# Conditioned transformer block with attention, convolution, pooling, squared-ReLU MLP and closing norm

A Trainium2 kernel in raw Bass, and a series of changes to it. Each change is traced through the code, then its result is given.

The sync engine streams weight half-units into the four slots of `raw`. The scalar engine copies each to `hi`, the vector engine stores `raw - hi` in `lo`, and the tensor engine accumulates three products per tile in the two PSUM banks `G`. The counters `lo_done`, `w_used` and `evac_done` order slot and bank reuse, and `Turns` with `LAPS` works out the wait values inside hardware loops. In the MLP, groups 0 to 2 add their down projections into `acc`, and group 3 applies the gate and updates `resid`. Squares of `resid` are gathered in `sqsum` and summed by the tensor engine, which then broadcasts the reciprocal root of their mean into `BC`, and the scaled `resid` leaves in four DMAs ordered by `out_ready`.

## The inputs

The reference program's inputs, by name, type and shape:

~~~text
x: float32 [1, 256, 2048]
norm_gain: float32 [1, 2048]
w_in: float32 [1, 2048, 8192]
conv_w: float32 [1, 3, 1024]
q_norm_gain: float32 [1, 128]
k_norm_gain: float32 [1, 128]
conv_out_gain: float32 [1, 1024]
attn_out_gain: float32 [1, 1024]
w_out: float32 [1, 2048, 2048]
c_2: float32 [1, 2048]
ctx_2: float32 [1, 256, 2048]
c_ctx_2: float32 [2048]
norm_attn_w_2: float32 [1, 2048]
norm_mlp_w_2: float32 [1, 2048]
w_ada_2: float32 [1, 2048, 12288]
b_ada_2: float32 [1, 12288]
w_in_2: float32 [1, 2048, 2560]
attn_sink_2: float32 [1, 16]
pool_w_2: float32 [1, 4, 256, 256]
pool_scale_2: float32 [1, 1024]
w_out_2: float32 [1, 2048, 2048]
w_mlp_up_2: float32 [1, 2048, 8192]
w_mlp_down_2: float32 [1, 8192, 2048]
final_norm_w_2: float32 [2048]
~~~

## The kernel

This version passes the check below. Parts that the changes do not touch are left out, as marked.

~~~python
from contextlib import ExitStack, contextmanager
import numpy as np
import concourse.bass as bass
from concourse import mybir
ALU = mybir.AluOpType
ACT = mybir.ActivationFunctionType
AX = mybir.AxisListType
F32 = mybir.dt.float32
F32R = mybir.dt.float32r
BF16 = mybir.dt.bfloat16
P = 128
T = 256
D = 2048
KT = D // P
HALF = KT // 2 * P
EPS = 1e-6
HD1 = 128
HD2 = 64
HEADS = 8
CONV_TILES = 8
UNITS_IN, UNITS_OUT = 64, 16
UNITS_KV, UNITS_Q, UNITS_U = 8, 8, 8
MLP_GROUPS = 4
U_OUT1 = UNITS_IN
U_KV = U_OUT1 + UNITS_OUT
U_Q = U_KV + UNITS_KV
U_POOL = U_Q + UNITS_Q
U_OUT2 = U_POOL + UNITS_U
U_MLP = U_OUT2 + UNITS_OUT
UNITS = U_MLP + MLP_GROUPS * 2 * KT
RING = 4
WINDOWS = (2, 4, 8, 16)
PAD = 8
WIDE = 2 * T + 2
VEC = {}
# ... lines 36 to 41 left out
NVEC = _at
ADA_TILES = 96
SH_A, SC_A, G_A, SH_M, SC_M, G_M = range(0, ADA_TILES, KT)
SCALE_LOADS = {U_KV + 2: 1, U_KV + 3: 1, U_KV + 4: 1, U_KV + 5: 1, U_KV + 6: 1, U_KV + 7: 2,
               U_Q: 2, U_Q + 1: 2, U_Q + 2: 2, U_Q + 3: 1}
LAPS = {
    "act w_out": {"nt": 4, "nt_hi": 4, "sqs": 4, "sq_ready": 4, "hi_done": 8},
    "act q": {"p_turned": 4, "p_copied": 4, "hi_done": 4, "values": 2, "nt_hi": 2, "tile": 2, "es_ready": 2, "probs_ready": 8},
    "act up": {"relu_done": 2, "nt_hi": 2, "hi_done": 4},
    "act down": {"hi_done": 4},
    "act last down": {"hi_done": 4, "sqs": 2, "sq_ready": 2},
    "dve w_out": {"seq": 4, "nt_ready": 4, "lo_done": 8, "nt": 4, "inC": 4, "sqs": 4, "sq_added": 4},
    "dve q": {"p_turned": 4, "p_copied2": 4, "rot": 2, "seq": 14, "rope_done": 2, "qr_ready": 2, "nt": 2, "inB": 2, "scores": 8, "negmax_ready": 2, "lo_done": 4, "tile": 2, "probs_scaled": 8},
    "dve w_out_2": {"lo_done": 8, "sqs": 4, "sq_added": 4, "x_hi": 4, "inA": 4},
    "dve up": {"relu_done": 2, "seq": 2, "lo_done": 4, "nt": 2, "inB": 2},
    "dve down": {"seq": 2, "lo_done": 4},
    "dve gate down": {"seq": 4, "lo_done": 8, "gate_taken": 2},
    "dve last down": {"seq": 6, "lo_done": 4, "sqs": 2, "sq_added": 2},
}
class Turns:
    def __init__(self):
        self.base, self.i, self.per, self.local = {}, None, {}, {}
    def value(self, name, back=0):
        v = self.base.get(name, 0) + self.local.get(name, 0) - back
        if self.i is None or not self.per.get(name, 0):
            return v
        return self.i * self.per[name] + v
    def next(self, name, back=0):
        self.local[name] = self.local.get(name, 0) + 1
        return self.value(name, back)
    def _close(self):
        for name, n in self.local.items():
            self.base[name] = self.base.get(name, 0) + n
        self.local = {}
    @contextmanager
    def lap(self, eng, n, name):
        self._close()
        per = LAPS.get(name, {})
        with eng.Fori(0, n) as i:
            self.i, self.per = i, per
            yield i
        assert self.local == per, (name, self.local)
        for name, count in per.items():
            self.base[name] = self.base.get(name, 0) + n * count
        self.i, self.per, self.local = None, {}, {}
def program(nc, t_in, out):
    with ExitStack() as ctx:
        def sb(name, shape, dt=F32):
            return ctx.enter_context(nc.sbuf_tensor(name, shape, dt))
        def sem(name):
            return ctx.enter_context(nc.semaphore(name))
# ... lines 93 to 119 left out
        W = sb("W", [P, 4096])
# ... lines 121 to 139 left out
        with nc.sbuf_tensor("x_tok", [P, 2, D], F32) as x_tok, nc.sbuf_tensor("ctx_tok", [P, 2, D], F32) as ctx_tok:
            pass
        with nc.sbuf_tensor("mix1", [P, 4, 8, T], F32) as mix1:
            pass
        y_attn, z_attn, y_conv, z_conv = (mix1[:, i] for i in range(4))
        with nc.sbuf_tensor("actC", [P, KT, 2 * T], F32R) as actC:
            pass
        with nc.sbuf_tensor("blk2", [P, 8192], F32) as blk2:
# ... lines 148 to 160 left out
        G = [ctx.enter_context(nc.psum_tensor(f"G{i}", [P, 512], F32)) for i in range(2)]
        ADA = ctx.enter_context(nc.psum_tensor("ADA", [P, 512], F32))
        M = ctx.enter_context(nc.psum_tensor("M", [P, 512], F32))
        S = [ctx.enter_context(nc.psum_tensor(f"S{i}", [P, 512], F32)) for i in range(4)]
        BC = M[:, 0:T]
        SUMS = S[1][:, 3 * P:3 * P + 4]
        ROT = M[:, T:2 * T]
        PART = S[0][:, 3 * P:3 * P + 4]
        CTX_BC = S[3][:, T:2 * T]
        ORDER = (0, 2, 1, 3)
# ... lines 171 to 218 left out
        def _(sp):
            stream, ada_w = t_in["stream"], t_in["w_ada"]
            def place(n):
                unit, half = n // 2, n % 2
                if U_Q <= unit < U_OUT2:
                    s = (unit - U_Q) // 2
                    unit = U_Q + s if (unit - U_Q) % 2 == 0 else U_POOL + 2 * (3 - s // 2) + s % 2
                return 2 * unit + half
            def weight(slot, n, first=False):
                row = place(n) if isinstance(n, int) else sp.snap(n)
                if not first:
                    free = n - 3 if isinstance(n, int) else sp.snap(n - 3)
                    sp.wait_ge(lo_done, free)
                src = stream[row] if isinstance(row, int) else stream[bass.ds(row, 1)].rearrange("a p n -> (a p) n")
                sp.dma_start(raw[:, slot, :], src).then_inc(raw_full[slot], 16)
            sp.dma_start(x_tok[:], t_in["x_tok"]).then_inc(tok_in, 16)
            for dst, name in ((vec, "vec"), (ident, "ident"), (ones, "ones")):
                sp.dma_start(dst[:], t_in[name]).then_inc(small_in, 16)
            sp.dma_start(maskb[:], t_in["masks"]).then_inc(small_in, 16)
            sp.dma_start(resid[:], t_in["xT"]).then_inc(resid_in, 16)
            for s in range(RING):
                weight(s, s, first=True)
            sp.dma_start(ctx_tok[:], t_in["ctx_tok"]).then_inc(ctxtok_in, 16)
            def ada_load(row, slot, event=None, value=0):
                if event is not None:
                    sp.wait_ge(event, value)
                sp.dma_start(ada_raw[:, slot].rearrange("p k n -> p (k n)"), ada_w[row]).then_inc(ada_full[slot], 16)
            for n in range(RING, 2 * RING):
                weight(n % RING, n)
# ... lines 248 to 259 left out
            for u in range(U_KV, U_OUT2):
# ... lines 261 to 264 left out
                weight((2 * u + 1) % RING, 2 * u + 9)
            def weights(first, last):
                with sp.Fori(0, 2 * (last - first) // RING) as i:
                    for j in range(RING):
                        weight(j, i * RING + 2 * first + 8 + j)
            def gate_load(k):
                m, g = divmod(k, 4)
                src = ada_w[5 * KT:6 * KT].rearrange("(n m) p (g c) -> m g p n c", m=4, g=4)[m, g]
                if k > 1:
                    sp.wait_ge(gate_taken, 1 * (k - 1))
                sp.dma_start(ada_raw[:, k % 2], src).then_inc(gate_full[k % 2], 16)
            at = U_OUT2
            for g in range(2):
                weights(at, U_MLP + 2 * KT * g + KT)
                if g == 0:
                    sp.wait_ge(pool_ready, 4)
                    gate_load(0)
                for i in range(8):
                    if 8 * g + i + 1 < KT:
                        gate_load(8 * g + i + 1)
                    at = U_MLP + 2 * KT * g + KT + 2 * i
                    for n in range(2 * at + 8, 2 * at + 12):
                        weight(n % RING, n)
                at += 2
            weights(at, UNITS - 4)
            for i in range(4):
                sp.wait_ge(out_ready, i + 1)
                sp.dma_start(out[:, 4 * i:4 * i + 4, :], resid[:, 4 * i:4 * i + 4, :]).then_inc(out_sent, 16)
            sp.wait_ge(out_sent, 64)
        def one(i, add=0):
            return slice(i + add, i + add + 1) if isinstance(i, int) else bass.ds(i + add if add else i, 1)
        class At:
            def __init__(self, base, per=0, i=0):
                self.base, self.per, self.i = base, per, i
            def unit(self, j, add=0, times=1):
                v = (self.base + j) * times + add
                return v if isinstance(self.i, int) and not self.i else self.i * (self.per * times) + v
            def loads(self, j, half):
                v = self.base // 2 + 2 + (2 * j + half) // 4
                return v if isinstance(self.i, int) and not self.i else self.i * (self.per // 2) + v
        @block.gpsimd
        def _(pool):
            pool.memset(neg_half[:], -0.5).then_inc(const_ready, 1)
            pool.memset(ms[:], 1.0).then_inc(const_ready, 1)
            pool.memset(ss[:], 0.0).then_inc(const_ready, 1)
            for t in range(2):
                pool.memset(sqsum[:, t * P:(t + 1) * P], 0.0).then_inc(sq_added, 1)
            pool.wait_ge(sq_added, 2)
            pool.memset(W[:, 2816:2818], 0.0).then_inc(const_ready, 1)
            pool.memset(cpad[:], 0.0).then_inc(const_ready, 1)
            pool.wait_ge(const_ready, 5)
            def power(n):
                pool.wait_ge(ms_ready, n)
                pool.tensor_tensor(rr[:], ms[:], neg_half[:], ALU.pow).then_inc(rstd_ready, 1)
            with pool.Fori(0, 12) as i:
                power(i + 1)
            pool.wait_ge(inB, 16)
            for s in range(4):
                pool.dma_start(ctx_raw[:, s], t_in["ctxT"][:, s]).then_inc(ctx_full[s], 16)
            with pool.Fori(0, 3) as i:
                for s in range(4):
                    pool.wait_ge(inC, i * 4 + s + 1)
                    pool.dma_start(ctx_raw[:, s:s + 1], t_in["ctxT"][:, bass.ds(i * 4 + 4 + s, 1)]).then_inc(ctx_full[s], 16)
            power(13)
            pool.wait_ge(w_used, 2 * U_KV + 8)
            pool.dma_start(inv_count, t_in["inv_count"]).then_inc(blk2_in, 16)
            pool.dma_start(rope, t_in["rope"]).then_inc(blk2_in, 16)
            pool.dma_start(rot, t_in["rot"]).then_inc(blk2_in, 16)
            pool.dma_start(sinks, t_in["sinks"]).then_inc(blk2_in, 16)
            pool.memset(upad2, 0.0).then_inc(sink_ready, 1)
            pool.wait_ge(ada_used, 2 * KT + KT)
            pool.dma_start(pool_w, t_in["pool_w"]).then_inc(pool_in, 16)
            pool.wait_ge(w_used, 2 * U_OUT2 + 2)
            pool.memset(gate_part, 0.0).then_inc(gate_zero, 1)
            power(14)
            pool.memset(acc, 0.0).then_inc(acc_zero, 1)
            power(15)
        @block.tensor
        def _(pe):
            turn = Turns()
            def half_unit(at, j, half, x, ready=None, ready_base=0, extra=0):
                slot = (2 * j + half) % RING
                pe.wait_ge(lo_done, at.unit(j, 1 + half, 2))
                if half == 0 and not (isinstance(at.i, int) and at.base + j < 2):
                    pe.wait_ge(evac_done, at.unit(j, -1))
                bank, wide = G[j % 2][:, 0:T], G[j % 2][:, 0:T + extra]
                for n in range(KT // 2):
# ... lines 352 to 357 left out
                    m = pe.matmul(bank, hi[:, slot, cols], x[:, k, T + extra:2 * T + extra], start=False, stop=(k == KT - 1),
                                  skip_group_check=True)
                m.then_inc(w_used, 1)
            def unit(at, j, x, ready=None, ready_base=0, ada=None):
                half_unit(at, j, 0, x, ready, ready_base)
                if ada is not None:
                    if ada % KT == 0 and ada > 0:
                        ada_turn()
                    else:
                        ada_rows(ada)
                half_unit(at, j, 1, x, ready, ready_base)
                if ada is not None and ada % KT == 0 and ada > 0:
                    ada_rows(ada)
            def pair_unit(at, j, x, ready=None, ready_base=0):
                pe.wait_ge(lo_done, at.unit(j, 2, 2))
                pe.wait_ge(evac_done, at.unit(j, -1))
                bank = G[j % 2]
                for k in range(KT):
                    slot, n = (2 * j + k // 8) % RING, k % 8
                    if ready is not None:
                        pe.wait_ge(ready, ready_base + k + 1)
                    cols = slice(n * P, (n + 1) * P)
                    pe.matmul(bank[:], hi[:, slot, cols], x[:, k, :], start=(k == 0), stop=False, skip_group_check=True)
                    m = pe.matmul(bank[:, 0:T], lo[:, slot, cols], x[:, k, 0:T], start=False, stop=(k == KT - 1),
                                  skip_group_check=True)
                    if n == 7:
                        m.then_inc(w_used, 1)
            def ada_rows(n):
                block, k = divmod(n, KT)
                if n == 0:
                    pe.wait_ge(c_ready, 2)
                elif k == 0:
                    pe.wait_ge(ada_added, block)
                slot, load = (0, n + 1) if n < 2 * KT else (n % 2, 2 * KT + (n - 2 * KT) // 2 + 1)
                pe.wait_ge(ada_full[slot], 16 * load)
                for g in range(4):
                    m = pe.matmul(ADA[32 * g:32 * g + 32, :], cpad[:, 4 * (k % 4) + g, 6 - 2 * (k // 4):38 - 2 * (k // 4)], ada_raw[:, slot, g, :],
                                  start=(k == 0), stop=(k == KT - 1), tile_position=(0, 32 * g), skip_group_check=True)
                m.then_inc(ada_used, 1)
# ... lines 397 to 402 left out
            def part_sums(n):
# ... lines 404 to 409 left out
                x.then_inc(part_summed, 1)
            def token_sums(tiles, wait_sq=True):
                if wait_sq:
                    pe.wait_ge(sq_ready, turn.next("sq"))
                n = turn.next("sum", 1)
                if not (isinstance(n, int) and n == 0):
                    pe.wait_ge(sum_taken, n)
                for c, x in enumerate(tiles):
                    m = pe.matmul(SUMS[:, c:c + 1], x, ones[:, 0:1], start=(c == 0), stop=(c == len(tiles) - 1),
                                  skip_group_check=True)
                m.then_inc(sum_ready, 1)
            def broadcast(dst=BC):
                pe.wait_ge(diag_ready, turn.next("norm"))
                pe.matmul(dst, ones[:], diag, start=True, stop=True, skip_group_check=True).then_inc(bc_ready, 1)
            def head_scores():
                pe.wait_ge(qk_ready, turn.next("head"))
# ... lines 426 to 432 left out
            def head_turn():
                pe.wait_ge(probs_scaled, turn.value("head"))
                for n in range(3):
                    m = pe.transpose(S[1][:, n * P:(n + 1) * P], P1[:, n * P:(n + 1) * P], ident[:])
                m.then_inc(p_turned, 1)
# ... lines 438 to 503 left out
            broadcast()
            def out_tiles(n, ks, ready=False):
                at, bank = At(U_OUT1), G[n % 2][:, 0:T]
                for k in ks:
# ... lines 508 to 515 left out
            for n in range(2):
                pe.wait_ge(lo_done, 2 * (U_OUT1 + n) + 1)
                pe.wait_ge(evac_done, U_OUT1 + n - 1)
                m = out_tiles(n, range(8), n == 0)
                if n == 0:
                    m.then_inc(w_used, 1)
            for n in range(2):
                pe.wait_ge(lo_done, 2 * (U_OUT1 + n) + 2)
                out_tiles(n, range(8, KT - 1), n == 0)
            out_tiles(0, (KT - 1,), True).then_inc(w_used, 2)
            out_tiles(1, (KT - 1,)).then_inc(w_used, 1)
            for n in range(2, UNITS_OUT):
                unit(At(U_OUT1), n, actB)
                if n == 5:
                    part_sums(7)
            def total_sums(n):
                pe.wait_ge(sq_added, 2 + 16 * n)
                turn.base["sq"] = turn.value("sq") + 16
                token_sums(ssum, wait_sq=False)
            def turn_values(y, evacuated, copied):
                pe.wait_ge(evac_done, evacuated)
                pe.wait_ge(v_copied, copied)
                pe.transpose(S[2][:, 0:P], y[:, 0:P], ident[:])
                pe.transpose(S[2][:, P:T], y[:, P:T], ident[:]).then_inc(v_turned, 1)
            def rotate(y, evacuated):
                pe.wait_ge(evac_done, evacuated)
                n = turn.next("rot", 1)
                if not (isinstance(n, int) and n == 0):
# ... lines 544 to 584 left out
            def tile_turn():
                for c in ORDER:
                    pe.wait_ge(probs_scaled, turn.next("scaled"))
                    for k in range(4):
                        m = pe.transpose(S[c][:, k * P:(k + 1) * P], probs[:, c, k * P:(k + 1) * P], ident[:])
                    m.then_inc(p_turned, 1)
            def tile_values(s):
                n = turn.next("values")
                pe.wait_ge(p_copied, n * 2 + HEADS)
                pe.wait_ge(p_copied2, n * 2)
                pe.wait_ge(inB, n + (KT - 1))
                pe.wait_ge(rope_done, turn.value("rot"))
                for k in range(4):
                    v = V2 if k < 2 else Vc
                    for h in range(2):
                        g = 128 * s + 64 * h
                        m = pe.matmul(M[64 * h:64 * h + 64, 0:T], v[:, k % 2, g:g + 64], turned[:, h, k, :],
                                      start=(k == 0), stop=(k == 3), tile_position=(0, 64 * h), skip_group_check=True)
                m.then_inc(head_ready, 1)
            def mix(i):
                pe.wait_ge(pooled_ready, i + 1)
                if i == 0:
                    pe.wait_ge(pool_in, 16)
                    pe.wait_ge(ada_added, 2 + 1)
                else:
                    pe.wait_ge(inP, 2 * i)
                for m in range(2):
                    for k in range(2):
                        x = pe.matmul(ADA[:, m * T:(m + 1) * T], pool_w[:, 3 - i, k, m * P:(m + 1) * P], pooled[:, k, :],
                                      start=(m == 0 and k == 0), stop=(m == 1 and k == 1), skip_group_check=True)
                x.then_inc(pool_ready, 1)
            def tiles_of(bank, ks, first=False, last=False):
                for k in ks:
                    if k < 8:
                        pe.wait_ge(inB, KT + (8 if k == 7 else 7))
                    else:
                        pe.wait_ge(inP, 2 * (3 - (k - 8) // 2) + k % 2 + 1)
                    slot, cols = k // 8, slice(k % 8 * P, (k % 8 + 1) * P)
                    pe.matmul(bank, hi[:, slot, cols], actB[:, k, 0:T], start=(first and k == ks[0]), stop=False, skip_group_check=True)
                    pe.matmul(bank, lo[:, slot, cols], actB[:, k, 0:T], start=False, stop=False, skip_group_check=True)
                    m = pe.matmul(bank, hi[:, slot, cols], actB[:, k, T:2 * T], start=False, stop=(last and k == ks[-1]),
                                  skip_group_check=True)
                return m
            turn.base["scaled"] = HEADS
            at = At(U_Q)
            for s in range(8):
                unit(at, 2 * s, actA)
                if s == 0:
                    turn_values(y2[:, 1], U_KV + 8, 11)
                if s == 3:
                    ada_turn()
                if s in (4, 5, 7):
                    mix(min(s - 4, 2))
# ... lines 638 to 640 left out
                rotate(y2[:, s % 2], U_Q + 2 * s + 1)
                if s < 3:
                    ada_rows(2 * KT + 7 + 4 * s)
                if s < 2:
                    ada_rows(2 * KT + 8 + 4 * s)
                half_unit(at, 2 * s + 1, 0, actA)
                if s:
                    tile_values((s - 1) % 2)
                else:
                    pe.wait_ge(v_copied, 12)
                tile_scores(s % 2)
                half_unit(at, 2 * s + 1, 1, actA)
                if s < 2:
                    ada_rows(2 * KT + 9 + 4 * s)
                    ada_rows(2 * KT + 10 + 4 * s)
            at, bank = At(U_OUT2), G[0][:, 0:T]
            pe.wait_ge(lo_done, at.unit(0, 2, 2))
            pe.wait_ge(evac_done, U_OUT2 - 1)
            tiles_of(bank, (0, 1, 2, 3, 4, 5, 6, 14, 15, 12, 13), first=True)
            tile_turn()
            tiles_of(bank, (10, 11))
            mix(3)
            tile_values(1)
            tiles_of(bank, (7,)).then_inc(w_used, 1)
            tiles_of(bank, (8, 9), last=True).then_inc(w_used, 1)
            unit(at, 1, actB)
            with turn.lap(pe, (UNITS_OUT - 2) // 2, "pe w_out_2") as i:
                for j in range(2):
                    unit(At(U_OUT2 + 2, 2, i), j, actB)
            def up_unit(at, j):
                half_unit(at, j, 0, actU, extra=2)
                half_unit(at, j, 1, actU, extra=2)
            def up_units(laps, base):
                with turn.lap(pe, laps, "pe mlp") as i:
                    for j in range(2):
                        up_unit(At(base, 2, i), j)
            def pair_units(laps, base, x):
                with turn.lap(pe, laps, "pe mlp") as i:
                    for j in range(2):
                        pair_unit(At(base, 2, i), j, x)
            def gate_sums():
# ... lines 682 to 689 left out
                    gate_sums()
                if g == 0:
                    at = At(base)
                    pe.wait_ge(shift_ready, 1)
                    half_unit(at, 0, 0, actU, inA, 2 * KT, extra=2)
                    total_sums(2)
                    half_unit(at, 0, 1, actU, inA, 2 * KT, extra=2)
                    broadcast()
                    up_unit(at, 1)
                    up_units(7, base + 2)
                else:
                    up_units(8, base)
                pair_unit(At(base + KT), 0, actB, inB, KT * (1 + g) + 8)
                pair_unit(At(base + KT), 1, actB)
                pair_units(7, base + KT + 2, actB)
            pe.wait_ge(sq_added, 1 + 16 * 3)
            pe.wait_ge(sum_taken, turn.next("sum", 1))
            for c in range(2):
                pe.matmul(SUMS[:, c:c + 1], ssum[c], ones[:, 0:1], start=(c == 0), stop=False, skip_group_check=True)
            pe.wait_ge(sq_ready, 2 * HEADS + CONV_TILES + 48)
            for c in range(2):
                m = pe.matmul(SUMS[:, c:c + 1], ss1[c], ones[:, 0:1], start=False, stop=(c == 1), skip_group_check=True)
            m.then_inc(sum_ready, 1)
            broadcast()
        @block.scalar
        def _(act):
            turn = Turns()
            def own(event):
                act.wait_ge(event, turn.next(event.name))
            def copy(dst, src):
                return act.activation(dst, src, ACT.Copy)
            def split(at, j, half=1):
                slot = (2 * j + half) % RING
                act.wait_ge(raw_full[slot], at.loads(j, half) * 16)
                act.wait_ge(w_used, at.unit(j, 1 + half, 2))
                copy(hi[:, slot], raw[:, slot]).then_inc(hi_done, 1)
                own(hi_done)
            def evacuated(at, j):
                act.wait_ge(evac_done, at.unit(j, 1))
            def evacuate(at, j, dst, func=ACT.Copy):
                act.wait_ge(w_used, at.unit(j, 2, 2))
                if not (isinstance(at.i, int) and at.base + j < 1):
                    act.wait_ge(evac_done, at.unit(j))
                act.activation(dst, G[j % 2][:, 0:T], func).then_inc(evac_done, 1)
                evacuated(at, j)
            def ada_copy(block):
                act.wait_ge(ada_used, (block + 1) * KT)
                copy(adas, ADA[:]).then_inc(ada_copied, 1)
                own(ada_copied)
            def high(dst, src):
                act.wait_ge(nt_ready, turn.next("nt"))
                copy(dst, src).then_inc(nt_hi, 1)
                own(nt_hi)
            def part_load(n, row):
                act.wait_ge(ada_taken, n)
                src = t_in["w_ada"][row] if isinstance(row, int) else t_in["w_ada"][bass.ds(row, 1)].rearrange("a p n -> (a p) n")
                act.dma_start(ada_raw[:, 1].rearrange("p k n -> p (k n)"), src).then_inc(ada_full[1], 16)
# ... lines 747 to 759 left out
            def sums_used():
                n = turn.value("sum")
                if not (isinstance(n, int) and n == 0):
                    act.wait_ge(sum_ready, n)
                turn.next("sum")
            def head_out(dst):
# ... lines 766 to 768 left out
                sums_used()
                act.activation(sq[:, 0], S[3][:, 0:T], ACT.Square).then_inc(sq_ready, 1)
                own(sq_ready)
            def head_body(n, prev):
# ... lines 773 to 789 left out
                act.activation(sq[:, 0], yq, ACT.Square)
                act.activation(sq[:, 1], yk, ACT.Square).then_inc(sq_ready, 1)
                own(sq_ready)
                split(at, 2, 0)
# ... lines 794 to 805 left out
            def conv_body(n, tail, i, block=None):
# ... lines 807 to 812 left out
                if tail:
                    act.wait_ge(qk_ready, HEADS)
                evacuate(at, 0, yq)
                split(at, 0)
# ... lines 817 to 832 left out
                sums_used()
                act.activation(sq[:, 1:2], y, ACT.Square).then_inc(sq_ready, 1)
                own(sq_ready)
                split(at, 3, 0)
# ... lines 837 to 861 left out
            cc = VEC["c"]
            act.activation(sm[:, 0:32], vec[:, cc:cc + 32], ACT.Exp, scale=-1.0).then_inc(c_exp, 1)
            own(c_exp)
            for k in range(KT):
# ... lines 866 to 877 left out
            def square(at, j, src):
                n = turn.next("sqs")
                evacuated(at, j)
                act.wait_ge(sq_added, n)
                act.activation(src[0], src[1], ACT.Square).then_inc(sq_ready, 1)
                own(sq_ready)
# ... lines 884 to 897 left out
            def value_copy(dst, count):
                act.wait_ge(v_turned, count)
                copy(dst, S[2][:, 0:T].rearrange("p (t n) -> p t n", t=2)).then_inc(v_copied, 1)
                own(v_copied)
# ... lines 902 to 925 left out
            def pool_high(i):
                for m in range(2):
                    high(actB[:, 8 + 2 * (3 - i) + m, 0:T], t4[:, m])
            def attended(n):
                act.wait_ge(head_ready, turn.next("values"))
                copy(actB[:, n // 2 + 4 * (n % 2), 0:T], M[:, 0:T]).then_inc(nt_hi, 1)
                own(nt_hi)
# ... lines 933 to 1001 left out
        def _(dve):
            turn = Turns()
            turn.base[sq_added.name] = 2
            def own(event):
                dve.wait_ge(event, turn.next(event.name))
            BC3 = BC.rearrange("p (a t) -> p a t", a=1)
            CTX_BC3 = CTX_BC.rearrange("p (a t) -> p a t", a=1)
            def seq(ins):
                ins.then_inc(dve_seq, 1)
                dve.wait_ge(dve_seq, turn.next("seq"))
            def tt(dst, a, b, op):
                return dve.tensor_tensor(dst, a, b, op)
            def split(at, j, half=1):
                slot = (2 * j + half) % RING
                dve.wait_ge(hi_done, at.unit(j, 5 + half, 2))
                tt(lo[:, slot], raw[:, slot], hi[:, slot], ALU.subtract).then_inc(lo_done, 1)
                own(lo_done)
            def summed(at, j):
                dve.wait_ge(w_used, at.unit(j, 2, 2))
                dve.wait_ge(evac_done, at.unit(j))
                return G[j % 2][:, 0:T].rearrange("p (a t) -> p a t", a=1)
            def evacuated(at, j):
                dve.wait_ge(evac_done, at.unit(j, 1))
            def low(dst_hi, dst_lo, src, done, tiles=1):
                dve.wait_ge(nt_hi, turn.next("nt"))
                tt(dst_lo, src, dst_hi, ALU.subtract).then_inc(done, tiles)
                for _ in range(tiles):
                    n = turn.next(done.name)
                dve.wait_ge(done, n)
            def diagonal(cols):
                dve.wait_ge(rstd_ready, turn.next("norm"))
                for t in range(2):
                    ins = dve.tensor_scalar(diag[:, t * P:(t + 1) * P], ident[:], rr[:, cols + t:cols + t + 1], None, ALU.mult)
                ins.then_inc(diag_ready, 1)
                own(diag_ready)
            def mean_square(src, n, width=2):
                dve.tensor_scalar(ms[:, 0:width], src, 1.0 / n, EPS, ALU.mult, ALU.add).then_inc(ms_ready, 1)
                own(ms_ready)
            def take_sums(dst, src, add=True):
                dve.wait_ge(sum_ready, turn.next("sum"))
                if add:
                    tt(dst, dst, src, ALU.add).then_inc(sum_taken, 1)
                    own(sum_taken)
                else:
                    dve.tensor_copy(dst, src).then_inc(sum_taken, 1)
                    own(sum_taken)
# ... lines 1048 to 1059 left out
            def col(name, k=0, n=1):
                a = VEC[name]
                return vec[:, a + k:a + k + n] if isinstance(k, int) else vec[:, bass.ds(k + a, n)]
# ... lines 1063 to 1091 left out
            def part_add(n):
                dve.wait_ge(part_summed, n + 1)
                at = 2 * KT + 4 * n
                tt(adav[:, 0, at:at + 4], PART, col("b_ada", at, 4), ALU.add).then_inc(part_added, 1)
                own(part_added)
# ... lines 1097 to 1108 left out
            def attended(i):
                seq(dve.scalar_tensor_tensor(z_attn[:, i], y_attn[:, i], col("attn_gain", i), z_attn[:, i], ALU.mult, ALU.mult))
# ... lines 1111 to 1142 left out
            def normed(tiles, z, n):
                bc = BC3.to_broadcast([P, n, T])
                tt(z[:, tiles], z[:, tiles], bc, ALU.mult).then_inc(nt_ready, 1)
                own(nt_ready)
# ... lines 1147 to 1242 left out
            def add_squares(s):
                dve.wait_ge(sq_ready, turn.next("sqs") + 2 * HEADS + CONV_TILES)
                tt(sqsum[:], sqsum[:], sq[:, s], ALU.add).then_inc(sq_added, 1)
                own(sq_added)
# ... lines 1247 to 1252 left out
            def out_lap(at, i, first=False):
                for j in range(4):
# ... lines 1255 to 1260 left out
                    if j == 3 and first:
                        part_take(2 * KT - 1)
                    tt(resid[:, u], resid[:, u], summed(at, j), ALU.add).then_inc(evac_done, 1)
                    dve.wait_ge(ctx_full[j], i * 16 + 16)
                    seq(dve.scalar_tensor_tensor(t4[:, 2:3], ctx_raw[:, j:j + 1], scale_a[:, 1, u], CTX_BC3, ALU.mult, ALU.mult))
# ... lines 1266 to 1275 left out
            take_sums(ss[:, 8:10], SUMS[:, 0:2], add=False)
            dve.wait_ge(sum_taken, turn.value("sum"))
            mean_square(ss[:, 8:10], D)
            seq(dve.memset(sqsum[:], 0.0))
            at = At(U_KV)
            def scaled_rope(y, dst, done=None):
                dve.wait_ge(rot_ready, turn.next("rot"))
                seq(tt(t2b, y, rope[:, 0], ALU.mult))
                tt(t2a, ROT, rope[:, 1], ALU.mult).then_inc(rope_done, 1)
                own(rope_done)
                dve.wait_ge(rope_done, turn.value("rot"))
# ... lines 1287 to 1302 left out
            def tile_softmax(s):
                for c in ORDER:
                    dve.wait_ge(scores_ready, turn.next("scores") + HEADS)
                    ins = dve.reduce_max(sm[:, c:c + 1], S[c][:], AX.X)
                seq(ins)
# ... lines 1308 to 1311 left out
            def tile_scale():
                dve.wait_ge(probs_ready, turn.next("tile") * 4 + HEADS)
                dve.wait_ge(es_ready, turn.value("tile"))
                seq(tt(sm[:, 24:28], sm[:, 20:24], sm[:, 16:20], ALU.add))
# ... lines 1316 to 1345 left out
            def pool_low(i):
                for m in range(2):
                    k = 8 + 2 * (3 - i) + m
                    low(actB[:, k, 0:T], actB[:, k, T:2 * T], t4[:, m], inP)
            def turned_copies():
                for t in range(2):
                    dve.wait_ge(p_turned, turn.next("p_turned") * 2 + HEADS)
                    dve.tensor_copy(turned[:, 1, :, t * P:(t + 1) * P],
                                    S[2 + t][:].rearrange("p (k t) -> p k t", k=4)).then_inc(p_copied2, 1)
                    own(p_copied2)
            def attended(n):
                k = n // 2 + 4 * (n % 2)
                low(actB[:, k, 0:T], actB[:, k, T:2 * T], M[:, 0:T], inB)
# ... lines 1359 to 1398 left out
            with turn.lap(dve, 4, "dve w_out_2") as i:
                at = At(U_OUT2, 4, i)
                for j in range(4):
                    u = bass.ds(i * 4 + j, 1)
                    split(at, j, 0)
                    dve.scalar_tensor_tensor(resid[:, u], summed(at, j), adav[:, 0, bass.ds(i * 4 + G_A + j, 1)],
                                             resid[:, u], ALU.mult, ALU.add).then_inc(evac_done, 1)
                    split(at, j)
                    dve.wait_ge(x_hi, turn.next("x_hi"))
# ... lines 1408 to 1411 left out
            take_sums(ss[:, 8:10], SUMS[:, 0:2], add=False)
            dve.wait_ge(sum_taken, turn.value("sum"))
            mean_square(ss[:, 8:10], D)
            seq(dve.memset(sqsum[:], 0.0))
            diagonal(0)
            dve.wait_ge(bc_ready, turn.value("norm"))
            seq(dve.tensor_copy(rstd_bc, BC))
            for g in range(MLP_GROUPS):
                base = U_MLP + 2 * KT * g
                with turn.lap(dve, 8, "dve up") as i:
                    for j in range(2):
                        at, u = At(base, 2, i), bass.ds(i * 2 + j, 1)
                        split(at, j, 0)
                        summed(at, j)
                        dve.reduce_sum(sm[:, 40 + j:41 + j], G[j % 2][:, T:T + 2], AX.X)
                        tt(scaled[:, j], G[j % 2][:, 0:T], rstd_bc, ALU.mult).then_inc(evac_done, 1)
                        split(at, j)
                        dve.wait_ge(relu_done, turn.next("relu_done"))
                        seq(tt(t4[:, 2 + j], t4[:, j], t4[:, j], ALU.mult))
                        low(actB[:, u, 0:T], actB[:, u, T:2 * T], t4[:, 2 + j:3 + j], inB)
                def down(at, j, u, splits, gate, final=None, last=False):
                    if splits:
                        split(at, j, 0)
                    second = G[j % 2][:, T:2 * T].rearrange("p (a t) -> p a t", a=1)
                    if gate is not None:
                        seq(dve.scalar_tensor_tensor(resid[:, u], acc[:, u], gate, resid[:, u], ALU.mult, ALU.add))
                    if gate is None:
                        seq(tt(acc[:, u], acc[:, u], summed(at, j), ALU.add))
                        tt(acc[:, u], acc[:, u], second, ALU.add).then_inc(evac_done, 1)
                    else:
                        seq(dve.scalar_tensor_tensor(resid[:, u], summed(at, j), gate, resid[:, u], ALU.mult, ALU.add))
                        dve.scalar_tensor_tensor(resid[:, u], second, gate, resid[:, u], ALU.mult,
                                                 ALU.add).then_inc(evac_done, 1)
                    if splits:
                        split(at, j)
                    if gate is not None and not last:
                        add_squares(j)
                        seq(dve.tensor_scalar(resid[:, u], resid[:, u], final, None, ALU.mult))
                if g == 0:
                    dve.wait_ge(acc_zero, 1)
                if g < 2:
                    if g == 0:
                        dve.wait_ge(gate_zero, 1)
                    with turn.lap(dve, 4, "dve gate down") as i:
                        for j in range(4):
                            down(At(base + KT, 4, i), j, bass.ds(i * 4 + j, 1), True, None)
                            if j % 2:
                                slot = j // 2
                                dve.wait_ge(gate_full[slot], i * 16 + 16 * (4 * g + 1))
                                dve.scalar_tensor_tensor(gate_part, ada_raw[:, slot].rearrange("p k n -> p (k n)"),
                                                         gate_c[:, bass.ds(i * 76 + (8 * 38 * g + 38 * slot + 6), 1)], gate_part,
                                                         ALU.mult, ALU.add).then_inc(gate_taken, 1)
                                own(gate_taken)
                elif g < MLP_GROUPS - 1:
                    with turn.lap(dve, 8, "dve down") as i:
                        for j in range(2):
                            down(At(base + KT, 2, i), j, bass.ds(i * 2 + j, 1), True, None)
                else:
                    dve.wait_ge(gate_summed, 1)
                    seq(tt(adav[:, 0, G_M:G_M + KT], S[0][:, 0:KT], col("b_ada", 5 * KT, KT), ALU.add))
                    with turn.lap(dve, 7, "dve last down") as i:
                        for j in range(2):
                            down(At(base + KT, 2, i), j, bass.ds(i * 2 + j, 1), True,
                                 adav[:, 0, bass.ds(i * 2 + G_M + j, 1)], vec[:, bass.ds(i * 2 + VEC["final"] + j, 1)])
                    for j in range(2):
                        k = KT - 2 + j
                        down(At(UNITS - 2), j, slice(k, k + 1), False, adav[:, 0, G_M + k:G_M + k + 1],
                             col("final", k), j == 1)
            take_sums(ss[:, 8:10], SUMS[:, 0:2], add=False)
            dve.wait_ge(sum_taken, turn.value("sum"))
            mean_square(ss[:, 8:10], D)
            seq(dve.tensor_scalar(resid[:, KT - 1], resid[:, KT - 1], col("final", KT - 1), None, ALU.mult))
            diagonal(0)
            dve.wait_ge(bc_ready, turn.value("norm"))
            for b in range(4):
                tiles = slice(4 * b, 4 * b + 4)
                tt(resid[:, tiles], resid[:, tiles], BC3.to_broadcast([P, 4, T]), ALU.mult).then_inc(out_ready, 1)
                own(out_ready)
def _units(w):
    n = w.shape[1] // P
    w = w.reshape(2, KT // 2, P, n, P).transpose(3, 0, 2, 1, 4)
    return w.reshape(2 * n, P, HALF)
def _interleave(*parts):
    n = parts[0].shape[0] // 2
    return np.stack([p.reshape(n, 2, P, HALF) for p in parts], axis=1).reshape(-1, P, HALF)
def _tiles(v):
    return v.reshape(-1, P).T
def constants():
    ident = np.eye(P, dtype=np.float32)
    sel = (np.arange(P)[:, None] % 32 == np.arange(2)).astype(np.float32)
    q, k = np.arange(P)[:, None], np.arange(P)[None, :]
    far = np.float32(-1e30)
# ... lines 1504 to 1521 left out
def kernel(**inputs):
# ... lines 1523 to 1562 left out
    for name, array in feed.items():
        arrays[name + "_dram"] = np.ascontiguousarray(array)
        aps[name] = nc.dram_tensor(name + "_dram", array.shape, mybir.dt.from_np(array.dtype), kind="ExternalInput").ap()
    out = nc.dram_tensor("out_dram", (P, KT, T), F32, kind="ExternalOutput").ap()
# ... lines 1567 to 1571 left out
~~~

## The check

Each version is built for the chip and then run in the instruction-level simulator with its race detector on. The run must end, and the outputs must be finite and agree with the reference within bounds. A version can fail by a data race (a PSUM bank conflict among them), a semaphore race, a deadlock, NaN or inf, wrong values, a read of memory that it has not written, or a refusal by the build. The simulator fills memory that was never written with NaN and refuses most reads of bytes that still belong to an earlier tile.

## Change 1, to the kernel above

~~~diff
--- before.py
+++ after.py
@@ -56,7 +56,7 @@
     "dve up": {"relu_done": 2, "seq": 2, "lo_done": 4, "nt": 2, "inB": 2},
     "dve down": {"seq": 2, "lo_done": 4},
     "dve gate down": {"seq": 4, "lo_done": 8, "gate_taken": 2},
-    "dve last down": {"seq": 6, "lo_done": 4, "sqs": 2, "sq_added": 2},
+    "dve last down": {"seq": 4, "lo_done": 4, "sqs": 2, "sq_added": 2},
 }
 class Turns:
     def __init__(self):
@@ -288,7 +288,7 @@
                 at += 2
             weights(at, UNITS - 4)
             for i in range(4):
-                sp.wait_ge(out_ready, i + 1)
+                sp.wait_ge(out_ready, 4 * i + 4)
                 sp.dma_start(out[:, 4 * i:4 * i + 4, :], resid[:, 4 * i:4 * i + 4, :]).then_inc(out_sent, 16)
             sp.wait_ge(out_sent, 64)
         def one(i, add=0):
@@ -702,14 +702,7 @@
                 pair_unit(At(base + KT), 0, actB, inB, KT * (1 + g) + 8)
                 pair_unit(At(base + KT), 1, actB)
                 pair_units(7, base + KT + 2, actB)
-            pe.wait_ge(sq_added, 1 + 16 * 3)
-            pe.wait_ge(sum_taken, turn.next("sum", 1))
-            for c in range(2):
-                pe.matmul(SUMS[:, c:c + 1], ssum[c], ones[:, 0:1], start=(c == 0), stop=False, skip_group_check=True)
-            pe.wait_ge(sq_ready, 2 * HEADS + CONV_TILES + 48)
-            for c in range(2):
-                m = pe.matmul(SUMS[:, c:c + 1], ss1[c], ones[:, 0:1], start=False, stop=(c == 1), skip_group_check=True)
-            m.then_inc(sum_ready, 1)
+            total_sums(3)
             broadcast()
         @block.scalar
         def _(act):
@@ -1433,20 +1426,18 @@
                     if splits:
                         split(at, j, 0)
                     second = G[j % 2][:, T:2 * T].rearrange("p (a t) -> p a t", a=1)
-                    if gate is not None:
-                        seq(dve.scalar_tensor_tensor(resid[:, u], acc[:, u], gate, resid[:, u], ALU.mult, ALU.add))
                     if gate is None:
                         seq(tt(acc[:, u], acc[:, u], summed(at, j), ALU.add))
                         tt(acc[:, u], acc[:, u], second, ALU.add).then_inc(evac_done, 1)
                     else:
-                        seq(dve.scalar_tensor_tensor(resid[:, u], summed(at, j), gate, resid[:, u], ALU.mult, ALU.add))
-                        dve.scalar_tensor_tensor(resid[:, u], second, gate, resid[:, u], ALU.mult,
+                        seq(tt(t4[:, j:j + 1], acc[:, u], summed(at, j), ALU.add))
+                        seq(tt(t4[:, 2 + j:3 + j], t4[:, j:j + 1], second, ALU.add))
+                        dve.scalar_tensor_tensor(resid[:, u], t4[:, 2 + j:3 + j], gate, resid[:, u], ALU.mult,
                                                  ALU.add).then_inc(evac_done, 1)
                     if splits:
                         split(at, j)
-                    if gate is not None and not last:
+                    if gate is not None:
                         add_squares(j)
-                        seq(dve.tensor_scalar(resid[:, u], resid[:, u], final, None, ALU.mult))
                 if g == 0:
                     dve.wait_ge(acc_zero, 1)
                 if g < 2:
@@ -1472,20 +1463,17 @@
                     with turn.lap(dve, 7, "dve last down") as i:
                         for j in range(2):
                             down(At(base + KT, 2, i), j, bass.ds(i * 2 + j, 1), True,
-                                 adav[:, 0, bass.ds(i * 2 + G_M + j, 1)], vec[:, bass.ds(i * 2 + VEC["final"] + j, 1)])
+                                 adav[:, 0, bass.ds(i * 2 + G_M + j, 1)])
                     for j in range(2):
                         k = KT - 2 + j
-                        down(At(UNITS - 2), j, slice(k, k + 1), False, adav[:, 0, G_M + k:G_M + k + 1],
-                             col("final", k), j == 1)
+                        down(At(UNITS - 2), j, slice(k, k + 1), False, adav[:, 0, G_M + k:G_M + k + 1])
             take_sums(ss[:, 8:10], SUMS[:, 0:2], add=False)
             dve.wait_ge(sum_taken, turn.value("sum"))
             mean_square(ss[:, 8:10], D)
-            seq(dve.tensor_scalar(resid[:, KT - 1], resid[:, KT - 1], col("final", KT - 1), None, ALU.mult))
             diagonal(0)
             dve.wait_ge(bc_ready, turn.value("norm"))
-            for b in range(4):
-                tiles = slice(4 * b, 4 * b + 4)
-                tt(resid[:, tiles], resid[:, tiles], BC3.to_broadcast([P, 4, T]), ALU.mult).then_inc(out_ready, 1)
+            for k in range(KT):
+                dve.scalar_tensor_tensor(resid[:, k], resid[:, k], col("final", k), BC, ALU.mult, ALU.mult).then_inc(out_ready, 1)
                 own(out_ready)
 def _units(w):
     n = w.shape[1] // P
~~~

The change takes the closing norm's squares through `total_sums(3)`, forms each gated tile in `t4` before one add into `resid`, and applies the `final` gain per tile with `BC`, counting `out_ready` per tile. Two things are to be checked: whether each output DMA's `out_ready` wait covers all four tiles it sends, and whether the `sq_added` wait in `total_sums(3)` matches the `add_squares` calls made.

Sixteen trips of `for k in range(KT)` each write `resid[:, k]` with `.then_inc(out_ready, 1)`, and `own(out_ready)` holds the vector engine until that write has completed. A count of n therefore means that tiles 0 to n - 1 are finished. The sync engine waits for 4, 8, 12 and 16 and sends four tiles after each wait. Every DMA reads finished tiles, and later trips write only tiles outside it.

`sq_added` starts with 2 from the two `pool.memset` calls on `sqsum`, and the two output projections add one per tile, 16 each, which gives 34. `"dve last down"` adds 2 in each of 7 laps. Both `down` calls after the lap also reach `add_squares`, since the test is now `gate is not None`. The total is 34 + 14 + 2 = 50, which is `2 + 16 * n` for n = 3. No add follows the fiftieth, so `sqsum` stands still while the tensor engine reads it, and each square counts once.

Verdict: it passes the check.

Result: the version passed the check.

## Change 2, on top of change 1

This one passes the check and is taken as given; a later change starts from it.

~~~diff
--- before.py
+++ after.py
@@ -1422,7 +1422,7 @@
                         dve.wait_ge(relu_done, turn.next("relu_done"))
                         seq(tt(t4[:, 2 + j], t4[:, j], t4[:, j], ALU.mult))
                         low(actB[:, u, 0:T], actB[:, u, T:2 * T], t4[:, 2 + j:3 + j], inB)
-                def down(at, j, u, splits, gate, final=None, last=False):
+                def down(at, j, u, splits, gate):
                     if splits:
                         split(at, j, 0)
                     second = G[j % 2][:, T:2 * T].rearrange("p (a t) -> p a t", a=1)
~~~

## Change 3, on top of change 1

~~~diff
--- before.py
+++ after.py
@@ -56,7 +56,7 @@
     "dve up": {"relu_done": 2, "seq": 2, "lo_done": 4, "nt": 2, "inB": 2},
     "dve down": {"seq": 2, "lo_done": 4},
     "dve gate down": {"seq": 4, "lo_done": 8, "gate_taken": 2},
-    "dve last down": {"seq": 4, "lo_done": 4, "sqs": 2, "sq_added": 2},
+    "dve last down": {"seq": 6, "lo_done": 4, "sqs": 2, "sq_added": 2},
 }
 class Turns:
     def __init__(self):
@@ -1426,6 +1426,8 @@
                     if splits:
                         split(at, j, 0)
                     second = G[j % 2][:, T:2 * T].rearrange("p (a t) -> p a t", a=1)
+                    if gate is not None:
+                        seq(dve.scalar_tensor_tensor(resid[:, u], acc[:, u], gate, resid[:, u], ALU.mult, ALU.add))
                     if gate is None:
                         seq(tt(acc[:, u], acc[:, u], summed(at, j), ALU.add))
                         tt(acc[:, u], acc[:, u], second, ALU.add).then_inc(evac_done, 1)
@@ -1463,10 +1465,11 @@
                     with turn.lap(dve, 7, "dve last down") as i:
                         for j in range(2):
                             down(At(base + KT, 2, i), j, bass.ds(i * 2 + j, 1), True,
-                                 adav[:, 0, bass.ds(i * 2 + G_M + j, 1)])
+                                 adav[:, 0, bass.ds(i * 2 + G_M + j, 1)], vec[:, bass.ds(i * 2 + VEC["final"] + j, 1)])
                     for j in range(2):
                         k = KT - 2 + j
-                        down(At(UNITS - 2), j, slice(k, k + 1), False, adav[:, 0, G_M + k:G_M + k + 1])
+                        down(At(UNITS - 2), j, slice(k, k + 1), False, adav[:, 0, G_M + k:G_M + k + 1],
+                             col("final", k), j == 1)
             take_sums(ss[:, 8:10], SUMS[:, 0:2], add=False)
             dve.wait_ge(sum_taken, turn.value("sum"))
             mean_square(ss[:, 8:10], D)
~~~

The change puts a gated add of `acc` into `resid` at the head of `down`, passes `final` and `last` arguments again, and sets the "dve last down" `seq` count to 6. Two things are to be checked: whether the `seq` entry equals the `seq` calls one lap makes, and whether each tile of `acc` enters `resid` exactly once.

A gated `down` call now makes three `seq` calls: the new add into `resid[:, u]`, and the two that form `t4[:, j:j + 1]` and `t4[:, 2 + j:3 + j]`. A lap makes two such calls, so six, and the entry reads `"seq": 6`. The assertion in `lap` holds and the `dve_seq` waits stay in step. The extra arguments fit the signature's `final=None, last=False`, and the body reads neither.

Groups 0 to 2 call `down` with a gate of `None` and gather their projections in `acc`. In group 3 the new line first adds gate times `acc[:, u]` to `resid[:, u]`. The next line forms `acc[:, u]` plus `summed(at, j)` in `t4`, `second` is added, and gate times that sum goes into `resid[:, u]` as well. Each of the 16 tiles thus receives `acc` twice and the fourth group once. `BC` scales a whole token by one number, so the closing norm cannot restore the proportion. Every step is ordered, the run ends, and `out` holds wrong values.

Verdict: it gives wrong values.

Result: the version gave wrong values.

~~~text
output 0 (1, 256, 2048): relative error 2.583e-01 (under 2e-2 is asked for); farthest at (0, 195, 675): 13.542717933654785 for 6.1515326499938965
~~~

## Change 4, on top of change 2

~~~diff
--- before.py
+++ after.py
@@ -613,13 +613,14 @@
                         x = pe.matmul(ADA[:, m * T:(m + 1) * T], pool_w[:, 3 - i, k, m * P:(m + 1) * P], pooled[:, k, :],
                                       start=(m == 0 and k == 0), stop=(m == 1 and k == 1), skip_group_check=True)
                 x.then_inc(pool_ready, 1)
-            def tiles_of(bank, ks, first=False, last=False):
+            def tiles_of(n, ks, first=False, last=False):
+                bank = G[n % 2][:, 0:T]
                 for k in ks:
                     if k < 8:
                         pe.wait_ge(inB, KT + (8 if k == 7 else 7))
                     else:
                         pe.wait_ge(inP, 2 * (3 - (k - 8) // 2) + k % 2 + 1)
-                    slot, cols = k // 8, slice(k % 8 * P, (k % 8 + 1) * P)
+                    slot, cols = 2 * n + k // 8, slice(k % 8 * P, (k % 8 + 1) * P)
                     pe.matmul(bank, hi[:, slot, cols], actB[:, k, 0:T], start=(first and k == ks[0]), stop=False, skip_group_check=True)
                     pe.matmul(bank, lo[:, slot, cols], actB[:, k, 0:T], start=False, stop=False, skip_group_check=True)
                     m = pe.matmul(bank, hi[:, slot, cols], actB[:, k, T:2 * T], start=False, stop=(last and k == ks[-1]),
@@ -653,17 +654,22 @@
                 if s < 2:
                     ada_rows(2 * KT + 9 + 4 * s)
                     ada_rows(2 * KT + 10 + 4 * s)
-            at, bank = At(U_OUT2), G[0][:, 0:T]
+            at = At(U_OUT2)
             pe.wait_ge(lo_done, at.unit(0, 2, 2))
             pe.wait_ge(evac_done, U_OUT2 - 1)
-            tiles_of(bank, (0, 1, 2, 3, 4, 5, 6, 14, 15, 12, 13), first=True)
+            tiles_of(0, (0, 1, 2, 3, 4, 5, 6, 14, 15, 12, 13), first=True)
             tile_turn()
-            tiles_of(bank, (10, 11))
+            tiles_of(0, (10, 11))
+            tile_values(1)
+            pe.wait_ge(lo_done, at.unit(1, 2, 2))
+            pe.wait_ge(evac_done, U_OUT2)
+            tiles_of(1, (0, 1, 2, 3), first=True)
             mix(3)
-            tile_values(1)
-            tiles_of(bank, (7,)).then_inc(w_used, 1)
-            tiles_of(bank, (8, 9), last=True).then_inc(w_used, 1)
-            unit(at, 1, actB)
+            tiles_of(1, (4, 5, 6, 14, 15, 12, 13, 10, 11))
+            tiles_of(0, (7,)).then_inc(w_used, 1)
+            tiles_of(1, (7,))
+            tiles_of(0, (8, 9), last=True).then_inc(w_used, 2)
+            tiles_of(1, (8, 9), last=True).then_inc(w_used, 1)
             with turn.lap(pe, (UNITS_OUT - 2) // 2, "pe w_out_2") as i:
                 for j in range(2):
                     unit(At(U_OUT2 + 2, 2, i), j, actB)
@@ -702,7 +708,14 @@
                 pair_unit(At(base + KT), 0, actB, inB, KT * (1 + g) + 8)
                 pair_unit(At(base + KT), 1, actB)
                 pair_units(7, base + KT + 2, actB)
-            total_sums(3)
+            pe.wait_ge(sq_added, 1 + 16 * 3)
+            pe.wait_ge(sum_taken, turn.next("sum", 1))
+            for c in range(2):
+                pe.matmul(SUMS[:, c:c + 1], ssum[c], ones[:, 0:1], start=(c == 0), stop=False, skip_group_check=True)
+            pe.wait_ge(sq_ready, 2 * HEADS + CONV_TILES + 48)
+            for c in range(2):
+                m = pe.matmul(SUMS[:, c:c + 1], ss1[c], ones[:, 0:1], start=False, stop=(c == 1), skip_group_check=True)
+            m.then_inc(sum_ready, 1)
             broadcast()
         @block.scalar
         def _(act):
~~~

The change interleaves the first two units of the second output projection through `tiles_of`, moves `mix(3)` after `tile_values(1)`, and sums the closing squares from `ssum` and then `ss1`. Two things are to be checked: whether the new order of PE waits can always be met by the other engines, and whether `ssum` is stable when read and counts each square once together with `ss1`.

Unit 1's tiles now follow waits on `lo_done` for `at.unit(1, 2, 2)`, which is 212, and on `evac_done` for `U_OUT2`, which is 104. `half_unit` reaches the same numbers for `unit(at, 1, actB)`. The `inB` and `inP` numbers depend on `k` alone, and `w_used` still rises by 1 + 2 + 1 = 4. What raises these counts before `mix(3)` is in the lines left out; none of the PE lines moved here touches `sqsum`, and the closing sum can be traced in full.

In the version it starts from, `down` calls `add_squares` for all 16 gated tiles, taking `sq_added` from 34 to 50. The tensor engine now waits for `1 + 16 * 3` = 49 and reads `ssum`, the views of `sqsum`, after the fifteenth add. The sixteenth add waits only for `sq_ready` at 48 + 24 = 72, raised by the scalar engine, and writes `sqsum[:]`. The vector engine next waits on the tensor engine in `take_sums`, after that write. Read and write are unordered: a data race on `sqsum`. The sixteenth square is also meant to enter through `ss1`, a double count if the sixteenth add lands in `sqsum` before the tensor engine reads it, but values are compared only after the run ends.

Verdict: it fails with a data race.

Result: the version failed with a data race.

~~~text
RaceCondition: Single-core race (core 0)
WRITE(sqsum) without proper synchronization with prior op READ(sqsum) which is PE instruction #11625, but this WRITE is only synchronized with PE instructions through #11624.
Prior Instruction I-8941 :  PE Matmult wait:S[sum_taken]>=26 out=[dt.float32@S1_set+384:[[512, 128], [1, 1]]] in=[dt.float32@ones_set:[[128, 128], [1, 1]], dt.float32@sqsum_set:[[256, 128], [1, 128]]] start_tensor_calc=True stop_tensor_calc=False tile_size=(128, 128) tile_position=(0, 0) 
Current Instruction I-15390 : DVE TensorTensor wait:S[sq_ready]>=72 out=[dt.float32@sqsum_set:[[256, 128], [1, 256]]] in=[dt.float32@sqsum_set:[[256, 128], [1, 256]], dt.float32@sq_set+256:[[512, 128], [1, 256]]] op=AluOpType.add  update:S[sq_added]++1
~~~
